# A change to a kernel

A Trainium2 kernel in Tile. Each change is traced through the code before it is run; then its result is given, and at the end why.

## The inputs

From the reference program:

~~~python
D_MODEL = 2048
BATCH = 1
SEQ = 256
DEPTH = 2
CHUNK = 64
N_A_LAYERS = DEPTH // 2
N_B_LAYERS = DEPTH - N_A_LAYERS
RWKV_HEAD = 64
RWKV_HEADS = D_MODEL // RWKV_HEAD
DECAY_LORA = 96
AAA_LORA = 96
MV_LORA = 64
GATE_LORA = 256
N_MIX = 6
LNX_EPS = 1e-5 * RWKV_HEAD
FOX_HEAD = 128
FOX_HEADS = D_MODEL // FOX_HEAD
Q_BLOCK = 128
D_FF = 4 * D_MODEL
RMS_EPS = 1e-6
kernel_name = "rwkv7_fox_yoco_hybrid"
_drawn_inputs = setup_inputs
def setup_inputs(seed: int = 0) -> dict:
    key = jax.random.key(seed)
    ks = iter(jax.random.split(key, 40))
    D = D_MODEL
    nrm = lambda shape, scale: jax.random.normal(next(ks), shape, jnp.float32) * scale
    unif = lambda shape, lo, hi: jax.random.uniform(next(ks), shape, jnp.float32, lo, hi)
    na, nb = N_A_LAYERS, N_B_LAYERS
    return {
        "x": nrm((BATCH, SEQ, D), 1.0),
        "mix_norm": 1.0 + nrm((DEPTH, D), 0.02),
        "ffn_norm": 1.0 + nrm((DEPTH, D), 0.02),
        "final_norm": 1.0 + nrm((D,), 0.02),
        "rwkv_x_mix": unif((na, N_MIX, D), 0.0, 1.0),
        "rwkv_w_rkv": nrm((na, 3, D, D), D ** -0.5),
        "rwkv_w0": unif((na, D), -6.0, -1.0),
        "rwkv_w1": nrm((na, D, DECAY_LORA), D ** -0.5),
        "rwkv_w2": nrm((na, DECAY_LORA, D), 0.5 * DECAY_LORA ** -0.5),
        "rwkv_a0": nrm((na, D), 0.1),
        "rwkv_a1": nrm((na, D, AAA_LORA), D ** -0.5),
        "rwkv_a2": nrm((na, AAA_LORA, D), AAA_LORA ** -0.5),
        "rwkv_v0": nrm((na - 1, D), 0.1),
        "rwkv_v1": nrm((na - 1, D, MV_LORA), D ** -0.5),
        "rwkv_v2": nrm((na - 1, MV_LORA, D), MV_LORA ** -0.5),
        "rwkv_g1": nrm((na, D, GATE_LORA), D ** -0.5),
        "rwkv_g2": nrm((na, GATE_LORA, D), GATE_LORA ** -0.5),
        "rwkv_k_k": 0.85 + nrm((na, D), 0.02),
        "rwkv_k_a": 1.0 + nrm((na, D), 0.02),
        "rwkv_r_k": nrm((na, RWKV_HEADS, RWKV_HEAD), 0.1),
        "rwkv_lnx_w": 1.0 + nrm((na, D), 0.02),
        "rwkv_lnx_b": nrm((na, D), 0.02),
        "rwkv_w_o": nrm((na, D, D), D ** -0.5),
        "kv_norm": 1.0 + nrm((D,), 0.02),
        "w_kvf": nrm((D, 2 * D + FOX_HEADS), D ** -0.5),
        "b_f": nrm((FOX_HEADS,), 0.1),
        "fox_w_q": nrm((nb, D, D), D ** -0.5),
        "fox_w_o": nrm((nb, D, D), D ** -0.5),
        "mlp_w_up": nrm((DEPTH, D, D_FF), D ** -0.5),
        "mlp_w_down": nrm((DEPTH, D_FF, D), D_FF ** -0.5),
    }
def setup_inputs(seed=0):
    import zlib
    import numpy as np
    out = dict(_drawn_inputs(seed))
    spreads = {}
    factors = {'final_norm': 25.468,
     'rwkv_w1': 4.344,
     'rwkv_w2': 4.286,
     'rwkv_k_k': 17.761,
     'rwkv_k_a': 4.313,
     'rwkv_lnx_w': 5.174,
     'rwkv_lnx_b': 4.873,
     'kv_norm': 16.942,
     'b_f': 2.721,
     'ffn_norm': 2.735}
    for name, (base, spread) in spreads.items():
        noise = np.random.default_rng([zlib.crc32(name.encode()), seed]).standard_normal(out[name].shape)
        drawn = base * np.exp(spread * noise) if base else spread * noise
        out[name] = __import__('jax').numpy.asarray(drawn.astype(out[name].dtype))
    for name, factor in factors.items():
        out[name] = (out[name] * factor).astype(out[name].dtype)
    return out
~~~

## The kernel

This version passes the check below. Parts that the changes do not touch are left out, as marked.

~~~python
import math
from contextlib import ExitStack
import numpy as np
import concourse.bass as bass
import concourse.tile as tile
from concourse import mybir
from concourse._compat import with_exitstack
F32 = mybir.dt.float32
F32R = mybir.dt.float32r
F16 = mybir.dt.float16
AF = mybir.ActivationFunctionType
ALU = mybir.AluOpType
PSUM = bass.MemoryType.PSUM
DRAM = bass.MemoryType.DRAM
P = 128
T = 256
D = 2048
KT = D // P
FF = 4 * D
CH = 64
NCH = T // CH
NPAIR = D // P
HEADS = 16
LN_EPS = 1e-5 * 64
RMS_EPS = 1e-6
CDEC = math.exp(-0.5)
NEG = -1.0e30
WK, WRAW, WSP = 4, 3, 3
# ... lines 29 to 35 stand in the diff
    for k, n in d.items():
        r[k] = (o, n)
        o += n
    return r, o
C32_OFF, C32_N = _offsets(C32)
C16_OFF, C16_N = _offsets(C16)
def shape_constants():
    p = np.arange(P)
    q = p % CH
# ... lines 45 to 51 stand in the diff
    c["scan"] = np.tile((np.arange(T) % CH != 0)[None, :], (P, 1))
    c["causal"] = np.where(p[None, :] <= p[:, None], 0.0, NEG)
    a32 = np.concatenate([np.asarray(c[k], np.float32) for k in C32], axis=1)
    e = {}
    for s in range(6):
        b = 1 << s
        m = half & (q[:, None] // (2 * b) == q[None, :] // (2 * b)) & (q[:, None] // b % 2 == 1) \
            & (q[None, :] // b % 2 == 0)
        f = np.eye(P) - m
        e[f"ib{s}"] = np.concatenate([f[0:CH, 0:CH], f[CH:P, CH:P]], axis=0)
        if s == 0:
            e["ib0t"] = np.concatenate([f[0:CH, 0:CH].T, f[CH:P, CH:P].T], axis=0)
    e["ids"] = np.concatenate([np.eye(CH), np.eye(CH)], axis=0)
    a16 = np.concatenate([np.asarray(e[k], np.float16) for k in C16], axis=1)
# ... lines 66 to 74 stand in the diff
}
SHARE_A = {"h": 3, "l": 3}
SHARE_B = {"h": 8, "l": 5}
PLAN_A = {
    "mr": (3.117, 3.255), "gk2": (2.804, 3.767), "prep5": (4.812, 5.199), "gk3": (3.779, 4.774), "gk0": (0.018, 1.0),
    "lw": (1.301, 1.351), "prep1": (2.24, 2.752), "prep7": (5.997, 6.874), "prep3": (3.133, 3.994),
    "prep6": (5.44, 5.729), "la": (-0.073, 0.944), "mv": (5.546, 6.186), "mk": (-0.011, 0.967),
    "prep0": (1.549, 2.333), "prep4": (3.923, 4.327), "prep2": (2.968, 3.282), "lg": (3.551, 4.149),
    "h": (-0.438, 0.641), "gate": (5.522, 6.28), "gk1": (2.069, 2.581), "inv0": (5.268, 6.426), "gr0": (3.9, 4.8),
    "gr1": (4.8, 5.5), "gr2": (5.5, 6.222), "gr3": (6.294, 6.9),
# ... lines 85 to 93 left out
AFTER = {"gate": ["lg"], "mv": [f"gk{g}" for g in range(4)], "mr": [],
         "wo2": ["rec5"], "wo3": ["rec5"], "wo0": ["wo2", "wo3"], "wo1": ["wo2", "wo3"]}
AFTER.update({f"prep{u}": [f"gk{u // 2}", "lw", "la"] for u in range(8)})
# ... lines 97 to 99 left out
def trunk_kernel(ctx: ExitStack, tc: tile.TileContext, xin, vecs, bfv, c32, c16, w_rkv, w1, w2, a1, a2, g1, g2,
                 w_o, w_kvf, fox_q, fox_o, w_up, w_down, out):
    nc = tc.nc
    mm = nc.tensor.matmul
    act = nc.scalar.activation
    V = nc.vector
    G = nc.gpsimd
    dma = nc.sync.dma_start
    ldma = nc.sync.dma_start
    sdma = nc.sync.dma_start
    nc.scalar.preload_act_table_set("natural_log_exp_and_others")
    cpool = ctx.enter_context(tc.tile_pool(name="const", bufs=1))
    wraw = ctx.enter_context(tc.tile_pool(name="wraw", bufs=4))
    wsp = ctx.enter_context(tc.tile_pool(name="wsp", bufs=5))
    big = ctx.enter_context(tc.tile_pool(name="big", bufs=1))
    psm = ctx.enter_context(tc.tile_pool(name="psm", bufs=4, space=PSUM))
    pss = ctx.enter_context(tc.tile_pool(name="pss", bufs=4, space=PSUM))
    dpool = ctx.enter_context(tc.tile_pool(name="scratch", bufs=1, space=DRAM))
    opA = big.tile([P, KT, 2, T], F32R, name="opA")
    opB = big.tile([P, KT, 2, T], F32R, name="opB")
# ... lines 120 to 126 stand in the diff
    dma(vec, vecs)
    k32 = cpool.tile([P, C32_N], F32, name="k32")
    dma(k32, c32)
    k16 = cpool.tile([P, C16_N], F16, name="k16")
    dma(k16, c16)
    bf = cpool.tile([HEADS, 1], F32, name="bf")
    dma(bf, bfv)
    ones = cpool.tile([P, P], F32, name="ones")
    G.memset(ones, 1.0)
    eps_r = cpool.tile([P, 1], F32, name="eps_r")
    G.memset(eps_r, RMS_EPS)
    eps_l = cpool.tile([P, 1], F32, name="eps_l")
    G.memset(eps_l, LN_EPS)
    negv = cpool.tile([P, 2 * KT], F32, name="negv")
    def C(n):
        o, m = (C32_OFF[n] if n in C32_OFF else C16_OFF[n])
        return (k32 if n in C32_OFF else k16)[:, o:o + m]
    def vcol(n, k):
        i = VIX[n] * KT + k
        return vec[:, i:i + 1]
    V.tensor_scalar(negv[:, 0:KT], vec[:, VIX["w0"] * KT:VIX["w0"] * KT + KT], -1.0, None, op0=ALU.mult)
    V.tensor_scalar(negv[:, KT:2 * KT], vec[:, VIX["a0"] * KT:VIX["a0"] * KT + KT], -1.0, None, op0=ALU.mult)
    def cp(n, o, i):
        if ENG[n] == "S":
            nc.scalar.copy(o, i)
        else:
            (V if ENG[n] == "V" else G).tensor_copy(o, i)
    def tt(n, o, a, b, op):
        (V if ENG[n] == "V" else G).tensor_tensor(o, a, b, op=op)
    def side(name):
        return pss.tile([P, 512], F32, tag="side", name=name)
    def bcast(ap, n):
        return ap[:, None, :].to_broadcast([ap.shape[0], n, ap.shape[1]])
    share = {"n": 0, "h": 0, "l": 0}
    def load_split(src, p, nk, n, per=1, wraw=wraw, wsp=wsp):
# ... lines 162 to 164 left out
        for k in range(0, nk, per):
# ... lines 166 to 172 left out
            (G if share["l"] and c % share["l"] == 0 else V).tensor_tensor(
# ... lines 174 to 176 left out
    def mm3(ps, wh, wl, xh, xl, first, last, bank_first=True):
        mm(ps, wh, xh, start=first and bank_first, stop=False, skip_group_check=True)
        mm(ps, wh, xl, start=False, stop=False, skip_group_check=True)
        mm(ps, wl, xh, start=False, stop=last, skip_group_check=True)
    def gemm_steps(w, col, xh, xl, evac, ks=None, ps=None, ready=None):
        ks = list(range(KT)) if ks is None else list(ks)
        if ps is None:
            ps = []
        fresh = not ps
        if fresh:
            ps += [psm.tile([P, 2, T], F32, tag="mm", name="mm") for _ in range(2)]
        for k0 in ks[::2]:
            hl = load_split(w[k0 * P:(k0 + 2) * P, col:col + 512].rearrange("(k p) n -> p k n", p=P), P, 2, 512)
            for kk in range(2):
                k = k0 + kk
                assert ready is None or ready(k)
                h, lo = hl[kk]
                for m in range(4):
                    mm3(ps[m // 2][:, m % 2, :], h[:, m * P:(m + 1) * P], lo[:, m * P:(m + 1) * P],
                        xh[:, k, :], xl[:, k, :], k == ks[0] and fresh, k == KT - 1, m % 2 == 0)
                yield
        if evac is not None:
# ... lines 199 to 201 left out
    def gemm_wide(w, col, x, name, pool, wpools, evac):
        wide["n"] += 1
        ps = [(psm if wide["n"] % 2 else pss).tile([P, 512], F32, tag="mm" if wide["n"] % 2 else "side", name="mmw")
              for _ in range(4)]
        for k0 in range(0, KT, WK):
            hl = load_split(w[k0 * P:(k0 + WK) * P, col:col + 512].rearrange("(k p) n -> p k n", p=P), P, WK, 512, 2,
                            *wpools)
            for kk in range(WK):
                k = k0 + kk
                h, lo = hl[kk]
                for m in range(4):
                    mm(ps[m], h[:, m * P:(m + 1) * P], x[:, k].rearrange("p h t -> p (h t)"), start=k == 0, stop=False,
                       skip_group_check=True)
                    mm(ps[m][:, 0:T], lo[:, m * P:(m + 1) * P], x[:, k, 0, :], start=False, stop=k == KT - 1,
                       skip_group_check=True)
# ... lines 217 to 223 left out
        for _ in gemm_steps(*args, **kw):
            pass
    def play(plan, streams, finished):
        order = sorted((b + (e - b) * (j + 0.5) / (streams[n][1] + 1), i, n)
                       for i, (n, (b, e)) in enumerate(plan.items()) for j in range(streams[n][1] + 1))
        for _, _, n in order:
            if n not in finished:
                assert all(m in finished for m in AFTER.get(n, ())), n
                if next(streams[n][0], finished) is finished:
                    finished.add(n)
# ... lines 234 to 243 left out
    def chain(*gens):
        for g in gens:
            yield from g
    class Norm:
        def __init__(self, pool, name):
            self.pool, self.name = pool, name
            self.acc = pool.tile([P, 2, T], F32, tag="nacc", name="nacc")
            self.first, self.tail = True, []
        def add(self, kp, last=False):
            xs = xT[:, 2 * kp:2 * kp + 2, :]
            if last:
                self.tail.append(self.pool.tile([P, 2, T], F32, tag="nsq", name="nsq"))
                act(self.tail[-1], xs, AF.Square)
            elif self.first:
                act(self.acc, xs, AF.Square)
                self.first = False
            else:
                sq = self.pool.tile([P, 2, T], F32, tag="nsq", name="nsq")
                act(sq, xs, AF.Square)
                G.tensor_tensor(self.acc, self.acc, sq, op=ALU.add)
        def ln(self):
            ps = side("nps")[:, 0:T]
            parts = [self.acc[:, 0, :], self.acc[:, 1, :]]
            if self.tail:
                a, b = self.tail
                V.tensor_tensor(a, a, b, op=ALU.add)
                V.tensor_tensor(a[:, 0, :], a[:, 0, :], a[:, 1, :], op=ALU.add)
                parts.append(a[:, 0, :])
            for j, t in enumerate(parts):
                mm(ps, ones, t, start=j == 0, stop=j == len(parts) - 1)
            self.l = self.pool.tile([P, T], F32, tag="nln", name="nln")
            act(self.l, ps, AF.Ln, bias=eps_r, scale=1.0 / D)
        def power(self, e, tag, scale=None):
            r = self.pool.tile([P, T], F32, tag=tag, name=tag)
            act(r, self.l, AF.Exp, scale=e)
            if scale is not None:
                V.tensor_scalar(r, r, scale, None, op0=ALU.mult)
            return r
    def operand(gain, kp, oh, ol):
        for k in (2 * kp, 2 * kp + 1):
            act(oh[:, k, :], xT[:, k, :], AF.Copy, scale=vcol(gain, k))
            V.scalar_tensor_tensor(ol[:, k, :], xT[:, k, :], vcol(gain, k), oh[:, k, :].bitcast(F32),
                                   op0=ALU.mult, op1=ALU.subtract)
    def split(src, oh, ol, gp=False):
        nc.scalar.copy(oh, src)
        (G if gp else V).tensor_tensor(ol, src, oh.bitcast(F32), op=ALU.subtract)
    def mlp(layer, norm, pool, wpools, a, b, final):
        r2 = None
        for c in range(FF // D):
            for g in range(4):
                def up_evac(i, t, g=g):
                    act(t, t, AF.Relu)
                    s = pool.tile([P, 2, T], F32, tag="ms", name="ms", bufs=3)
                    G.tensor_tensor(s, t, t, op=ALU.mult)
                    k = 4 * g + 2 * i
                    split(s, b[:, k:k + 2, 0, :], b[:, k:k + 2, 1, :])
                gemm_wide(w_up[layer], c * D + g * 512, a, "mt", pool, wpools, up_evac)
                if r2 is None:
                    norm.ln()
                    r2 = norm.power(-1.0, "nr2")
            for g in range(4):
                def down_evac(i, t, g=g, c=c):
                    k = 4 * g + 2 * i
                    V.tensor_tensor(t, t, bcast(r2, 2), op=ALU.mult)
                    xs = xT[:, k:k + 2, :]
                    end = c == FF // D - 1
                    (V if end and g == 3 else G).tensor_tensor(xs, xs, t, op=ALU.add)
                    if end:
                        final(2 * g + i)
                gemm_wide(w_down[layer, c * D:(c + 1) * D, :], g * 512, b, "mt", pool, wpools, down_evac)
    HA, HB = slice(0, 64), slice(64, 128)
# ... lines 315 to 323 stand in the diff
    def c3(t):
        return t.rearrange("p (c t) -> p c t", c=NCH)
    def c8(t):
        if len(t.shape) == 3:
            return t.rearrange("p q (c t) -> p (q c) t", c=NCH)
        return t.rearrange("p q c t -> p (q c) t")
    evpool = ctx.enter_context(tc.tile_pool(name="evac", bufs=2))
    def evac_copy(t, b, ps):
        cp(f"ev{b}", t, ps)
    def spill_evac(dst, g):
        def ev(b, ps):
            t = evpool.tile([P, 2, T], F32, tag="ev", name="ev")
            evac_copy(t, b, ps)
            sdma(dst[2 * g + b], fl(t))
        return ev
    ipctx, ppctx = ExitStack(), ExitStack()
    ip = ipctx.enter_context(tc.tile_pool(name="inv", bufs=1, reuse_waits="tile"))
    pp = ppctx.enter_context(tc.tile_pool(name="proj", bufs=1, reuse_waits="tile"))
    hT = pp.tile([P, KT, T + 1], F32, name="hT")
    dT = xT
    G.memset(hT[:, :, 0:1], 0.0)
    gh = pp.tile([P, 2, T], F32, name="gh")
    rs = gh[:, 0, :]
# ... lines 347 to 356 stand in the diff
    def on(n):
        return lambda k: k % MIX[n][0] < MIX[n][1]
    def h_d(k):
        V.scalar_tensor_tensor(hT[:, k, 1:], xT[:, k, :], vcol("mix0", k), rs, op0=ALU.mult, op1=ALU.mult)
        (V if on("h")(k) else G).tensor_tensor(dT[:, k, :], hT[:, k, 0:T], hT[:, k, 1:], op=ALU.subtract)
    def h_steps():
        for k in range(KT):
            h_d(k)
            mixed["h"] = k + 1
            yield
    def mix(n, k, fast):
        assert k < mixed["h"]
        xs = pp.tile([P, T], F32, tag="xs", name="xs", bufs=3)
        if fast:
            V.scalar_tensor_tensor(xs, dT[:, k, :], vcol(f"xm{n}", k), hT[:, k, 1:], op0=ALU.mult, op1=ALU.add)
        else:
            act(xs, dT[:, k, :], AF.Copy, scale=vcol(f"xm{n}", k))
            G.tensor_tensor(xs, xs, hT[:, k, 1:], op=ALU.add)
        return xs
    def mix_steps(n, oh, ol, fast):
        for k in range(KT):
            split(mix(n, k, fast(k)), oh[:, k, :], ol[:, k, :], ENG["mixl"] == "G")
            mixed[n] = k + 1
            yield
    def lora_in(n, w, rank, nk, fast, done):
        nm = (rank + P - 1) // P
        ps = side("lps").rearrange("p (m t) -> p m t", m=2)
        for k0 in range(0, KT, nk):
            raw = wraw.tile([P, nk, rank], F32, tag="wr", name="wr")
            dma(raw, w[k0 * P:(k0 + nk) * P, :].rearrange("(k p) n -> p k n", p=P))
            for kk in range(nk):
                k = k0 + kk
                xs = mix(n, k, fast(k))
                for m in range(nm):
                    c0, c1 = m * P, min(rank, (m + 1) * P)
                    mm(ps[0:c1 - c0, m, :], raw[:, kk, c0:c1], xs, start=k == 0 and m == 0, stop=k == KT - 1,
                       skip_group_check=True)
                yield
        done(ps)
    def sigmoid_tail(o, e):
        act(e, e, AF.Ln, bias=ones[0:e.shape[0], 0:1])
        act(o, e, AF.Exp, scale=-1.0)
    th = pp.tile([96, T], F32, name="th")
    ah = pp.tile([96, T], F32, name="ah")
    def w_done(ps):
        act(th, ps[0:96, 0, :], AF.Exp, scale=-2.0)
        sigmoid_tail(th, th)
        V.tensor_scalar(th, th, 2.0, -1.0, op0=ALU.mult, op1=ALU.add)
    def a_done(ps):
        nc.scalar.copy(ah, ps[0:96, 0, :])
    def g_done(ps):
        act(gh, ps, AF.Exp, scale=-1.0)
        sigmoid_tail(gh, gh)
    def gate_steps():
        for g in range(4):
            raw = wraw.tile([P, 2, 512], F32, tag="wr", name="wr")
            dma(raw, g2[:, 512 * g:512 * g + 512].rearrange("(k p) n -> p k n", p=P))
            ev = spill_evac(s_g, g)
            for b in range(2):
                ps = psm.tile([P, 2, T], F32, tag="mm", name="mmg")
                for m in range(2):
                    c = (2 * b + m) * P
                    for kk in range(2):
                        mm(ps[:, m, :], raw[:, kk, c:c + P], gh[:, kk, :], start=kk == 0 and m == 0, stop=kk == 1,
                           skip_group_check=True)
                ev(b, ps)
                yield
    onesr = cpool.tile([P, P], F32R, name="onesr")
    V.tensor_copy(onesr, C("onesbd"))
    def head_sum(name, pool, x):
        h = pool.tile([P, 2 * T], F32R, tag="hsh", name="hsh", bufs=1)
        lo = pool.tile([P, 2 * T], F32R, tag="hsl", name="hsl", bufs=1)
        cp(name + "h", h, fl(x))
        tt(name + "l", lo, fl(x), h.bitcast(F32), ALU.subtract)
        ps = side(name)
        mm(ps, onesr, h, start=True, stop=False)
        mm(ps, onesr, lo, start=False, stop=True)
        return ps
    kraw = {}
    def k_evac(g):
        def ev(b, ps):
            t = pp.tile([P, 2, T], F32, tag="kr", name="kr", bufs=4)
# ... lines 439 to 443 left out
    def prep_steps(u):
        p0 = 2 * u
        if u % 2 == 0:
            g = u // 2
            for n, w in (("w", w2), ("a", a2)):
                wa[n] = pp.tile([96, 512], F32, tag=f"{n}2", name=f"{n}2", bufs=1)
                dma(wa[n], w[:, 512 * g:512 * g + 512])
        def tmp(tag, bufs=1):
            return pp.tile([P, 2, T], F32, tag=tag, name=tag, bufs=bufs)
        cs, a = tmp("cs"), tmp("ka")
        kr = kraw[u]
        kk, sq = tmp("kkk"), tmp("ksq")
        for q in range(2):
            act(kk[:, q, :], kr[:, q, :], AF.Copy, scale=vcol("kk", p0 + q))
        act(sq, kk, AF.Square)
        ss = head_sum("kss", pp, sq)
        V.tensor_scalar(fl(sq), ss, 1e-24, None, op0=ALU.max)
        yield
        for w, x, bias, dst in ((wa["w"], th, 0, cs), (wa["a"], ah, KT, a)):
            ps = side("lo2").rearrange("p (m t) -> p m t", m=2)
            for m in range(2):
                c = (2 * (u % 2) + m) * P
                mm(ps[:, m, :], w[:, c:c + P], x, start=m == 0, stop=True, skip_group_check=True)
            for m in range(2):
                i = bias + p0 + m
                act(dst[:, m, :], ps[:, m, :], AF.Exp, scale=-1.0, bias=negv[:, i:i + 1])
            sigmoid_tail(dst, dst)
            yield
        act(sq, sq, AF.Ln)
        act(sq, sq, AF.Exp, scale=-0.5)
        tt("kkn", kk, kk, sq, ALU.mult)
        for m in range(2):
            V.tensor_tensor_scan(cs[:, m, :], C("scan"), cs[:, m, :], 0.0, op0=ALU.mult, op1=ALU.add)
        yield
        e1 = pp.tile([P, 2 * NCH, CH + 1], F32, tag="ke", name="ke")
        G.memset(e1[:, :, 0:1], 1.0)
        act(e1[:, :, 1:CH + 1], c8(cs), AF.Exp, scale=-CDEC)
        cp("wcc", WC[:, p0:p0 + 2, :], e1[:, :, CH].rearrange("p (q c) -> p q c", q=2))
        sdma(s_e3[u].rearrange("p (c t) -> p c t", t=CH), e1[:, :, 1:CH + 1])
        e2 = cs
        act(e2, cs, AF.Exp, scale=CDEC)
        k2 = tmp("kk2")
        for q in range(2):
            V.tensor_scalar(k2[:, q, :], a[:, q, :], -1.0, vcol("ka", p0 + q), op0=ALU.add, op1=ALU.mult)
        V.scalar_tensor_tensor(k2, k2, 1.0, kr, op0=ALU.add, op1=ALU.mult)
        sdma(s_k2[u], fl(k2))
        yield
        at = sq
# ... lines 492 to 501 stand in the diff
        def t16(tag, bufs=2):
            return ip.tile([P, 8, CH], F16, tag=tag, name=tag, bufs=bufs)
        def quad(ps, lhs, rhs, start=True):
            for c in range(8):
                for hs in (HA, HB):
                    mm(ps[hs, c, :], lhs[hs, c, :], rhs[hs, c, :] if len(rhs.shape) == 3 else rhs[hs], start=start,
                       stop=True, skip_group_check=True)
        def prod(lhs, rhs, name):
            ps = side(name).rearrange("p (c t) -> p c t", t=CH)
# ... lines 511 to 535 stand in the diff
        cl, chh, X, Y = t16("cl"), t16("chh"), t16("X"), t16("Y")
        tt("chh", chh, bh, bcast(C("ids"), 8), ALU.add)
        V.tensor_tensor(X, prod(chh, C("ids"), "i0"), bcast(C("ib0"), 8), op=ALU.mult)
        tt("y0", Y, chh, bcast(C("ib0t"), 8), ALU.mult)
        yield
        tt("cl", cl, cn, bh, ALU.subtract)
        for s in range(1, 6):
            t1 = t16("t1")
            V.tensor_tensor(t1, prod(chh, X, "i1"), bcast(C(f"ib{s}"), 8), op=ALU.mult)
            yield
            xp, yp = prod(Y, t1, "i2"), prod(t1, Y, "i3")
            X, Y = t16("X"), t16("Y")
            cp("xc", X, xp)
            cp("yc", Y, yp)
            yield
        ps = side("i4").rearrange("p (c t) -> p c t", t=CH)
        for c in range(8):
            for first, lhs in ((True, chh), (False, cl)):
                for hs in (HA, HB):
                    mm(ps[hs, c, :], lhs[hs, c, :], X[hs, c, :], start=first, stop=not first, skip_group_check=True)
        t1 = t16("t1")
        V.tensor_tensor(t1, bcast(C("ids"), 8), ps, op=ALU.subtract)
        yield
        ps = prod(t1, Y, "i5")
        Yf = ip.tile([P, 8, CH], F32, tag="cn", name="Yf", bufs=2)
# ... lines 561 to 567 stand in the diff
        return gemm_steps(w_rkv[0], 512 * g, opAH, opAL, spill_evac(s_r, g), ready=lambda k: k < mixed[0])
    def gv(g):
        return gemm_steps(w_rkv[2], 512 * g, opBH, opBL, spill_evac(s_v, g), ready=lambda k: k < mixed[2])
    streams = {"h": (h_steps(), KT), "mk": (mix_steps(1, opBH, opBL, on("k")), KT), "mr": (mix_steps(0, opAH, opAL, on("r")), KT),
               "mv": (mix_steps(2, opBH, opBL, on("v")), KT), "lw": (lora_in(3, w1, 96, 8, on("w"), w_done), KT),
               "la": (lora_in(4, a1, 96, 8, on("a"), a_done), KT), "lg": (lora_in(5, g1, 256, 4, on("g"), g_done), KT),
               "gate": (gate_steps(), 8)}
    for g in range(4):
        streams[f"gk{g}"], streams[f"gr{g}"], streams[f"gv{g}"] = (gk(g), KT), (gr(g), KT), (gv(g), KT)
    for u in range(U):
        streams[f"prep{u}"], streams[f"inv{u}"] = (prep_steps(u), PREP), (inv_steps(u), INV)
    share.update(SHARE_A)
    play(PLAN_A, streams, finished)
# ... lines 581 to 693 stand in the diff
        V.tensor_scalar(st, st, 1.0 / 64, None, op0=ALU.mult)
        tt("ctr", y3, y3, st[:, :, None].to_broadcast([P, 8, CH]), ALU.subtract)
        sq = rp.tile([P, 8, CH], F32, tag="hsh", name="ysq", bufs=1)
        act(sq, y3, AF.Square)
        var = rp.tile([P, 8], F32, tag="var", name="var")
        V.tensor_reduce(var, sq, axis=mybir.AxisListType.X, op=ALU.add)
# ... lines 700 to 724 stand in the diff
            xr = mp.tile([P, 2, T], F32, tag="mt", name="xr", bufs=3)
            ldma(xr, xsrc[:, 2 * kp:2 * kp + 2, :])
            if g >= 2:
                part = mp.tile([P, 2, T], F32, tag="ms", name="part", bufs=3)
                ldma(fl(part), s_p[kp])
                G.tensor_tensor(xr, xr, part, op=ALU.add)
            V.tensor_tensor(xT[:, 2 * kp:2 * kp + 2, :], ps, xr, op=ALU.add)
            norm.add(kp)
            operand("ffn0", kp, opBH, opBL)
        return o_evac
    po = [[], []]
    for u in range(U):
        streams[f"rec{u}"] = (rec_steps(u), REC)
    for i in range(2):
        streams[f"wo{i}"] = (gemm_steps(w_o, 512 * i, opAH, opAL, None, range(0, 12), po[i]), 12)
        streams[f"wo{2 + i}"] = (gemm_steps(w_o, 1024 + 512 * i, opAH, opAL, spill_evac(s_p, 2 + i), range(0, 12)), 12)
# ... lines 741 to 748 left out
    def after0(kp):
        norm2.add(kp)
        operand("kvn", kp, opBH, opBL)
    with tc.tile_pool(name="mraw0", bufs=WRAW, reuse_waits="tile") as mr, \
            tc.tile_pool(name="msp0", bufs=WSP, reuse_waits="tile") as ms, \
            tc.tile_pool(name="mlp0", bufs=2, reuse_waits="tile") as mp:
        for g in range(4):
            gemm_group(w_o, 512 * g, opAH, opAL, o_evac_for(g), range(12, 16), po[g] if g < 2 else None)
# ... lines 757 to 759 left out
    with tc.tile_pool(name="fox", bufs=2, reuse_waits="tile") as fp:
# ... lines 761 to 763 left out
        hl = load_split(w_kvf[:, 2 * D:2 * D + HEADS].rearrange("(k p) n -> p k n", p=P), P, KT, HEADS, KT)
        zp = side("zp")[0:HEADS, 0:T]
        for k in range(KT):
            mm3(zp, *hl[k], opBH[:, k, :], opBL[:, k, :], k == 0, k == KT - 1)
# ... lines 768 to 771 left out
        V.tensor_tensor(z, zp, rkv[0:HEADS, :], op=ALU.mult)
        V.tensor_scalar(z, z, bf, None, op0=ALU.add)
        V.tensor_scalar(za, z, -1.0, None, op0=ALU.mult)
        V.tensor_tensor(za, z, za, op=ALU.max)
        act(za, za, AF.Exp, scale=-1.0)
        act(za, za, AF.Ln, bias=ones[0:HEADS, 0:1])
        V.scalar_tensor_tensor(z, z, 0.0, za, op0=ALU.min, op1=ALU.subtract)
        V.memset(za, 1.0)
        cum = fp.tile([HEADS, T], F32, name="cum", bufs=1)
        V.tensor_tensor_scan(cum, za, z, 0.0, op0=ALU.mult, op1=ALU.add)
        ctp = side("ctp")
        for b in range(2):
            nc.tensor.transpose(ctp[:, b * HEADS:(b + 1) * HEADS], cum[:, b * P:(b + 1) * P],
                                C("ident")[0:HEADS, 0:HEADS])
        V.tensor_copy(cT.rearrange("p b h -> p (b h)"), ctp[:, 0:2 * HEADS])
        dma(s_c, cum)
        for g in range(4):
            def k_ev(b, ps, g=g):
                m = 4 * g + 2 * b
                V.tensor_tensor(kT[:, m:m + 2, :], ps, bcast(rkv, 2), op=ALU.mult)
            gemm_group(w_kvf, 512 * g, opBH, opBL, k_ev)
        rT = fp.tile([P, 2], F32, name="rT", bufs=1)
        rps = side("rT")
        for i in range(2):
            nc.tensor.transpose(rps[:, i * P:(i + 1) * P], rkv[:, i * P:(i + 1) * P], C("ident"))
        V.tensor_copy(rT, rps.rearrange("p (i n) -> p i n", n=P)[:, 0:2, 0])
        for g in range(4):
            ps = [psm.tile([P, 512], F32, tag="mm", name="mmv") for _ in range(2)]
            for k0 in range(0, KT, 2):
                c = D + 512 * g
                hl = load_split(w_kvf[k0 * P:(k0 + 2) * P, c:c + 512].rearrange("(k p) n -> p k n", p=P), P, 2, 512)
                for kk in range(2):
                    k = k0 + kk
                    for i in range(2):
                        t = slice(i * P, (i + 1) * P)
                        mm(ps[i], opBH[:, k, t], hl[kk][0], start=k == 0, stop=False)
                        mm(ps[i], opBL[:, k, t], hl[kk][0], start=False, stop=False)
                        mm(ps[i], opBH[:, k, t], hl[kk][1], start=False, stop=k == KT - 1)
# ... lines 810 to 815 left out
        def head_steps(h):
# ... lines 817 to 819 left out
            G.tensor_tensor(csb[:, 0:P], csb[:, P:2 * P], C("causal"), op=ALU.subtract)
            G.tensor_tensor(csb[:, 2 * P:3 * P], csb[:, 2 * P:3 * P], C("causal"), op=ALU.subtract)
            sp = side("sp")
# ... lines 823 to 843 left out
                nc.tensor.transpose(tp[:, i * P:(i + 1) * P], lg[:, i * P:(i + 1) * P], C("ident"))
# ... lines 845 to 874 left out
        for g in range(4):
            def fo_evac(b, ps, g=g):
                kp = 2 * g + b
                xs = xT[:, 2 * kp:2 * kp + 2, :]
# ... lines 879 to 886 left out
    with tc.tile_pool(name="mlp1", bufs=2, reuse_waits="tile") as mp, \
            tc.tile_pool(name="mraw1", bufs=WRAW, reuse_waits="tile") as mr, \
            tc.tile_pool(name="msp1", bufs=WSP, reuse_waits="tile") as ms:
# ... lines 890 to 897 left out
        for kp in range(KT // 2):
            xs = xT[:, 2 * kp:2 * kp + 2, :]
# ... lines 900 to 945 left out
~~~

## The check

Each version is built for the chip and then run in the instruction-level simulator with its race detector on. The run must end, and the outputs must be finite and agree with the reference within bounds. A version can fail by a data race, a semaphore race, a deadlock, NaN or inf, wrong values, a read of memory that it has not written, or a refusal by the build. The simulator fills memory that was never written with NaN and refuses most reads of bytes that still belong to an earlier tile. Tile gives a tile its slot at its first write; tiles of one tag take their slots in the order in which the code first writes them, while other ready work may be reordered; a deadlock over slots is found when the kernel is built.

## Change 1, to the kernel above

~~~diff
--- before.py
+++ after.py
@@ -29,7 +29,7 @@
 VEC = ["mix0", "mix1", "ffn0", "ffn1", "fin", "kvn", "xm0", "xm1", "xm2", "xm3", "xm4", "xm5",
        "w0", "a0", "kk", "ka", "rk", "lnw", "lnb"]
 VIX = {n: i for i, n in enumerate(VEC)}
-C32 = {"ident": 128, "mle": 64, "mlt": 64, "nmlt": 64, "onesbd": 128, "scan": 256, "causal": 128}
+C32 = {"ident": 128, "mle": 64, "mgt": 64, "nmlt": 64, "onesbd": 128, "scan": 256, "causal": 128}
 C16 = {"ib0t": 64, "ids": 64, "ib0": 64, "ib1": 64, "ib2": 64, "ib3": 64, "ib4": 64, "ib5": 64}
 def _offsets(d):
     o, r = 0, {}
@@ -45,7 +45,7 @@
     c = {}
     c["ident"] = np.eye(P)
     c["mle"] = (q[:, None] <= np.arange(CH)[None, :])
-    c["mlt"] = (q[:, None] < np.arange(CH)[None, :])
+    c["mgt"] = (q[:, None] > np.arange(CH)[None, :])
     c["nmlt"] = -(q[:, None] < np.arange(CH)[None, :]).astype(np.float32)
     half = (p[:, None] // CH == p[None, :] // CH)
     c["onesbd"] = half
@@ -66,9 +66,9 @@
     return np.ascontiguousarray(a32), np.ascontiguousarray(a16)
 ENG = {
     "kssh": "S", "kssl": "V", "bsh": "S", "bsl": "V", "ev0": "S", "ev1": "V", "mixl": "V", "kkn": "G", "wcc": "G",
-    "kka": "V", "bka": "G", "bkb": "V", "bh": "S", "chh": "V", "cl": "G", "y0": "G", "yc": "S", "xc": "S", "ra": "G",
-    "vt": "S", "bks": "G", "bkt": "S", "sw": "V", "zt": "V", "ua": "S", "ub": "S", "yt": "V", "ctr": "V", "yea": "G",
-    "yeb": "V", "ybv": "V", "ygt": "G",
+    "kka": "V", "bka": "G", "bkb": "V", "bh": "S", "chh": "V", "cl": "G", "y0": "G", "yc": "S", "xc": "S", "ra": "V", "dg": "V", "at": "S", "pa": "S", "pz": "S", "bt": "S", "kt": "S", "u0": "S", "s0": "S", "y0": "S", "yn": "V",
+    "vt": "S", "ctr": "V",
+    "ybv": "V", "ygt": "G",
 }
 MIX = {
     "h": (2, 0), "k": (2, 2), "r": (2, 2), "v": (3, 1), "w": (3, 3), "a": (2, 0), "g": (3, 3),
@@ -120,7 +120,7 @@
     opAH, opAL, opBH, opBL = opA[:, :, 0, :], opA[:, :, 1, :], opB[:, :, 0, :], opB[:, :, 1, :]
     xT = big.tile([P, KT, T], F32, name="xT")
     xsrc = xin.rearrange("(k p) t -> p k t", p=P)
-    XG = ((0, 5), (5, 10), (10, 14), (14, 16))
+    XG = ((0, 4), (4, 8), (8, 12), (12, 16))
     for k0, k1 in XG:
         dma(xT[:, k0:k1, :], xsrc[:, k0:k1, :])
     vec = cpool.tile([P, len(VEC) * KT], F32, name="vec")
@@ -315,9 +315,8 @@
     U = NPAIR // 2
     def scratch(name, w=2 * T):
         return dpool.tile([U, P, w], F32, name=name)
-    s_r, s_v, s_g, s_k2, s_e3, s_at, s_y, s_zk, s_p = (scratch(f"s_{n}")
-                                                 for n in ("r", "v", "g", "k2", "e3", "at", "y", "zk", "p"))
-    s_bk = scratch("s_bk", 2 * NCH * P)
+    s_r, s_v, s_g, s_k2, s_e3, s_at, s_b, s_k, s_y, s_p = (
+        scratch(f"s_{n}") for n in ("r", "v", "g", "k2", "e3", "at", "b", "k", "y", "p"))
     WC = cpool.tile([P, NPAIR, NCH], F32, name="WC")
     def fl(t):
         return t.rearrange("p a b -> p (a b)") if len(t.shape) == 3 else t.rearrange("p a b c -> p (a b c)")
@@ -347,10 +346,12 @@
     ps = side("hps")[:, 0:T]
     for i, (k0, k1) in enumerate(XG):
         sq = hT[:, k0:k1, 1:]
-        act(sq, xT[:, k0:k1, :], AF.Square)
-        part = pp.tile([P, T], F32, tag="xs", name="part", bufs=3)
-        V.tensor_reduce(part, sq.rearrange("p k t -> p t k"), axis=mybir.AxisListType.X, op=ALU.add)
-        mm(ps, ones, part, start=i == 0, stop=i == 3)
+        if i % 2 == 0:
+            act(sq, xT[:, k0:k1, :], AF.Square)
+        else:
+            V.tensor_tensor(sq, xT[:, k0:k1, :], xT[:, k0:k1, :], op=ALU.mult)
+        for k in range(k0, k1):
+            mm(ps, ones, hT[:, k, 1:], start=k == 0, stop=k == KT - 1)
     act(rs, ps, AF.Ln, bias=eps_r, scale=1.0 / D)
     act(rs, rs, AF.Exp, scale=-0.5)
     mixed = {"h": 0, 0: 0, 1: 0, 2: 0}
@@ -492,10 +493,10 @@
         V.scalar_tensor_tensor(c8(at), c8(kk), -1.0, e1[:, :, 0:CH], op0=ALU.mult, op1=ALU.mult)
         sdma(s_at[u], fl(at))
         tt("kka", kk, kk, a, ALU.mult)
-        bk = pp.tile([P, 2, NCH, P], F32, tag="bk", name="bk")
-        tt("bka", c8(bk[:, :, :, 64:128]), c8(k2), c8(e2), ALU.mult)
-        tt("bkb", c8(bk[:, :, :, 0:64]), c8(kk), c8(e2), ALU.mult)
-        sdma(s_bk[u], fl(bk))
+        for n, x, dst in (("bkb", kk, s_b), ("bka", k2, s_k)):
+            t = tmp("bk", 2)
+            tt(n, t, x, e2, ALU.mult)
+            sdma(dst[u], fl(t))
         yield
     PREP = 6
     def inv_steps(u):
@@ -511,25 +512,14 @@
             quad(ps, lhs, rhs)
             return ps
         AT = ip.tile([P, 8, CH], F32, tag="AT", name="AT")
-        BK = ip.tile([P, 8, P], F32, tag="BKi", name="BKi")
+        Bt = ip.tile([P, 8, CH], F32, tag="Bt", name="Bt")
         ldma(AT.rearrange("p c t -> p (c t)"), s_at[u])
-        ldma(BK.rearrange("p c t -> p (c t)"), s_bk[u])
-        yield
-        gb = side("g1b").rearrange("p (c t) -> p c t", t=CH)
-        gk = side("g1k").rearrange("p (c t) -> p c t", t=CH)
-        for c in range(8):
-            for hs in (HA, HB):
-                mm(gb[hs, c, :], BK[hs, c, 0:64], AT[hs, c, :], start=True, stop=True, skip_group_check=True)
-            for hs, ho in ((HA, HB), (HB, HA)):
-                mm(gk[ho, c, :], BK[hs, c, 64:128], AT[hs, c, :], start=True, stop=True, skip_group_check=True)
-            if c == 3:
-                yield
+        ldma(Bt.rearrange("p c t -> p (c t)"), s_b[u])
+        yield
+        ga = side("g1").rearrange("p (c t) -> p c t", t=CH)
+        quad(ga, Bt, AT)
         cn = ip.tile([P, 8, CH], F32, tag="cn", name="cn", bufs=2)
-        V.tensor_tensor(cn, gb, bcast(C("nmlt"), 8), op=ALU.mult)
-        yield
-        zk = ip.tile([P, 8, CH], F32, tag="zk", name="zk")
-        V.tensor_tensor(zk, gk, bcast(C("mlt"), 8), op=ALU.mult)
-        sdma(s_zk[u], zk.rearrange("p c t -> p (c t)"))
+        V.tensor_tensor(cn, ga, bcast(C("nmlt"), 8), op=ALU.mult)
         bh = t16("bh")
         cp("bh", bh, cn)
         yield
@@ -561,7 +551,7 @@
         V.tensor_tensor(Yf, Y, ps, op=ALU.add)
         sdma(s_y[u], Yf.rearrange("p c t -> p (c t)"))
         yield
-    INV = 17
+    INV = 15
     def gk(g):
         return gemm_steps(w_rkv[1], 512 * g, opBH, opBL, k_evac(g), ready=lambda k: k < mixed[1])
     def gr(g):
@@ -581,113 +571,118 @@
     ppctx.close()
     rpctx = ExitStack()
     rp = rpctx.enter_context(tc.tile_pool(name="rec", bufs=2, reuse_waits="tile"))
-    ye = rp.tile([P, 8, P], F32, name="ye", bufs=1)
-    G.memset(ye, 0.0)
     def rec_steps(u):
         p0 = 2 * u
-        RA = xT[:, 8 * (u % 2):8 * (u % 2) + 8, :].rearrange("p (q c) t -> p q c t", q=2)
-        BK = rp.tile([P, 2, NCH, P], F32, tag="BK", name="BK", bufs=1)
-        L2 = rp.tile([P, 2, NCH, T], F32, tag="L2", name="L2", bufs=1)
-        Yf = rp.tile([P, 2, NCH, CH], F32, tag="yf", name="yf", bufs=2)
-        Tt = rp.tile([P, 2, NCH, 2, CH], F32, tag="Tt", name="Tt", bufs=2)
+        I2 = ((HA, HB, C("ident")[HA, 0:64]), (HB, HA, C("ident")[HB, 64:128]))
+        def t64(name, bufs=2):
+            return rp.tile([P, 8, CH], F32, tag=name, name=name, bufs=bufs)
+        def c64(name):
+            return side(name).rearrange("p (c t) -> p c t", t=CH)
         def ld(tag, s, bufs=1):
             t = rp.tile([P, 2, T], F32, tag=tag, name=tag, bufs=bufs)
             ldma(fl(t), s[u])
             return t
-        ve = rp.tile([P, 2 * T + CH], F32, tag="v", name="v", bufs=1)
-        v = ve[:, CH:]
-        ldma(v, s_v[u])
-        ldma(ve[:, 0:CH], s_v[u][:, 2 * T - CH:])
-        bks = s_bk[u].rearrange("p (c x y) -> p c x y", x=2, y=CH)
-        ldma(c8(BK[HA]), bks[HA].rearrange("p c x y -> p c (x y)"))
+        def q(dst, lhs, rhs, start=True):
+            mm(dst, lhs, rhs, start=start, stop=True, skip_group_check=True)
+        mats = xT[:, 8 * (u % 2):8 * (u % 2) + 8, :].rearrange("p (x c) t -> p x (c t)", x=4)
+        mats = mats.rearrange("p x (c t) -> p x c t", t=CH)
+        bT, kT_, gb, gk = (mats[:, i] for i in range(4))
+        a8, b8, k8, yf = (c8(ld(n, s)) for n, s in (("a", s_at), ("b", s_b), ("k", s_k), ("yf", s_y)))
+        v = ld("v", s_v)
+        r, e3, k2 = ld("r", s_r), ld("e3", s_e3), ld("k2", s_k2)
+        gt = ld("gt", s_g)
+        yield
+        ra, dg = t64("ra"), t64("dg")
+        tt("ra", ra, c8(r), c8(e3), ALU.mult)
+        tt("dg", dg, bcast(C("ids"), 8), WC[:, p0:p0 + 2, :].rearrange("p q c -> p (q c)")[:, :, None]
+           .to_broadcast([P, 8, CH]), ALU.mult)
+        zp, ap = c64("zkt"), c64("at")
+        for c in range(8):
+            for hs, _, i in I2:
+                q(zp[hs, c, :], a8[hs, c, :], k8[hs, c, :])
+                q(ap[hs, c, :], a8[hs, c, :], i)
+        zkT, aT = t64("zkT", 1), t64("aT", 1)
+        V.tensor_tensor(zkT, zp, bcast(C("mgt"), 8), op=ALU.mult)
+        cp("at", aT, ap)
+        yield
+        ap, zp = c64("pa"), c64("pz")
+        for c in range(8):
+            for hs, ho, _ in I2:
+                q(ap[hs, c, :], aT[hs, c, :], yf[hs, c, :])
+                q(zp[ho, c, :], zkT[hs, c, :], yf[hs, c, :])
+        aY, zY = t64("aY"), t64("zY", 1)
+        cp("pa", aY, ap)
+        cp("pz", zY, zp)
+        yield
+        vp, gbp, gkp = c64("vt"), c64("g2b"), c64("g2k")
+        v8, vT = c8(v), t64("vT", 1)
+        for c in range(8):
+            for hs, ho, i in I2:
+                q(vp[ho, c, :], v8[hs, c, :], i)
+        cp("vt", vT, vp)
+        for c in range(8):
+            for hs, ho, _ in I2:
+                q(gbp[hs, c, :], b8[hs, c, :], ra[hs, c, :])
+                q(gkp[ho, c, :], k8[hs, c, :], ra[hs, c, :])
+        V.tensor_tensor(gb, gbp, bcast(C("mle"), 8), op=ALU.mult)
+        V.tensor_tensor(gk, gkp, bcast(C("mle"), 8), op=ALU.mult)
+        yield
+        bp, kp = c64("bt"), c64("kt")
+        for c in range(8):
+            for hs, ho, _ in I2:
+                q(bp[hs, c, :], b8[hs, c, :], dg[hs, c, :])
+                q(kp[ho, c, :], k8[hs, c, :], dg[hs, c, :])
+        cp("bt", bT, bp)
+        cp("kt", kT_, kp)
+        yield
         for i in range(2):
-            ldma(c8(BK[HB, :, :, i * CH:(i + 1) * CH]), bks[HB, :, 1 - i, :])
-        r, e3, k2 = ld("r", s_r), ld("e3", s_e3), ld("k2", s_k2)
-        sat, szk = (s[u].rearrange("p (c t) -> p c t", t=CH) for s in (s_at, s_zk))
-        ldma(c8(RA)[HA, :, 0:64], sat[HA])
-        ldma(c8(RA)[HB, :, 0:64], szk[HB])
-        ldma(c8(RA)[HA, :, 192:256], szk[HA])
-        ldma(c8(RA)[HB, :, 192:256], sat[HB])
-        ldma(fl(Yf), s_y[u])
-        gt = ld("gt", s_g)
-        if u < 2:
-            G.memset(c8(RA[HA, :, :, 128:192]), 0.0)
-            G.memset(c8(RA[HB, :, :, 64:128]), 0.0)
-        G.memset(Tt[HA, :, 0, 0, :], 0.0)
-        G.memset(Tt[HB, :, 0, 1, :], 0.0)
-        yield
-        tt("ra", c8(RA[HA, :, :, 64:128]), c8(r[HA]), c8(e3[HA]), ALU.mult)
-        tt("ra", c8(RA[HB, :, :, 128:192]), c8(r[HB]), c8(e3[HB]), ALU.mult)
-        Tf = Tt.rearrange("p q c h n -> p (q c) h n")
-        for q in range(2):
-            vt = c3(side("vt"))
-            for c in range(NCH):
-                w = (4 * q + c) * CH
-                nc.tensor.transpose(vt[:, c, :], ve[:, w:w + 2 * CH], C("ident"))
-            cp("vt", Tt[HB, q, :, 0, :], vt[HB, :, 0:64])
-            if q == 0:
-                cp("vt", Tf[HA, 0:3, 1, :], vt[HA, 1:4, 64:128])
-                cp("vt", Tf[HA, 7, 1, :], vt[HA, 0, 64:128])
-            else:
-                cp("vt", Tf[HA, 3:7, 1, :], vt[HA, :, 64:128])
-            yield
-        ga, gb = (side(n).rearrange("p (c t) -> p c t", t=CH) for n in ("g2a", "g2b"))
-        B8, R8, L8 = c8(BK), c8(RA), c8(L2)
+            V.scalar_tensor_tensor(k2[:, i, :], r[:, i, :], vcol("rk", p0 + i), k2[:, i, :], op0=ALU.mult, op1=ALU.mult)
+        bs = head_sum("bs", rp, k2)
+        bv = rp.tile([P, 2 * T], F32, tag="bv", name="bv", bufs=2)
+        V.tensor_tensor(bv, bs, fl(v), op=ALU.mult)
+        yield
+        u0p, s0p, y0p = c64("u0"), c64("s0"), c64("y0")
         for c in range(8):
-            mm(ga[:, c, :], B8[HA, c, :], R8[HA, c, 64:128], start=True, stop=True, skip_group_check=True)
-            mm(gb[:, c, :], B8[HB, c, :], R8[HB, c, 128:192], start=True, stop=True, skip_group_check=True)
-        V.tensor_tensor(L8[:, :, 64:128], ga, bcast(C("mle"), 8), op=ALU.mult)
-        yield
-        V.tensor_tensor(L8[:, :, 128:192], gb, bcast(C("mle"), 8), op=ALU.mult)
-        for q in range(2):
-            tt("bks", BK[:, q], BK[:, q], WC[:, p0 + q, :, None].to_broadcast([P, NCH, P]), ALU.mult)
-        yield
-        for q in range(2):
-            bkt = c3(side("bkt"))
-            for c in range(NCH):
-                nc.tensor.transpose(bkt[:, c, :], BK[:, q, c, :], C("ident"))
-            cp("bkt", L2[:, q].rearrange("p c (x y) -> p c x y", x=4)[:, :, 0::3, :],
-                           bkt.rearrange("p c (x y) -> p c x y", x=2))
-            yield
-        for q in range(2):
-            V.scalar_tensor_tensor(k2[:, q, :], r[:, q, :], vcol("rk", p0 + q), k2[:, q, :], op0=ALU.mult, op1=ALU.mult)
-        bs = head_sum("bs", rp, k2)
-        bv = rp.tile([P, 2, T], F32, tag="bv", name="bv", bufs=1)
-        V.tensor_tensor(fl(bv), bs, v, op=ALU.mult)
-        yield
+            for hs, ho, _ in I2:
+                for dst, lhs in ((u0p, zY), (s0p, kT_), (y0p, gk)):
+                    q(dst[hs, c, :], lhs[ho, c, :], vT[ho, c, :])
+        U, s0, y0 = t64("U"), t64("s0", 1), t64("y0", 1)
+        cp("u0", U, u0p)
+        cp("s0", s0, s0p)
+        cp("y0", y0, y0p)
+        yield
+        S = t64("S")
+        for c in range(NCH):
+            last = c == NCH - 1
+            bank = side("us")[:, 0:256].rearrange("p (x q n) -> p x q n", x=2, q=2)
+            up, sp = bank[:, 0], bank[:, 1]
+            U2, S2, s2 = (t.rearrange("p (q c) n -> p q c n", q=2) for t in (U, S, s0))
+            if c:
+                for j in range(2):
+                    for hs, _, _ in I2:
+                        q(up[hs, j, :], aY[hs, 4 * j + c, :], S[hs, 4 * j + c, :], j == 0)
+                V.tensor_tensor(U2[:, :, c, :], up, U2[:, :, c, :], op=ALU.add)
+                if not last:
+                    for j in range(2):
+                        for hs, _, _ in I2:
+                            q(sp[hs, j, :], dg[hs, 4 * j + c, :], S[hs, 4 * j + c, :], False)
+                yield
+            if not last:
+                for j in range(2):
+                    for hs, _, _ in I2:
+                        q(sp[hs, j, :], bT[hs, 4 * j + c, :], U[hs, 4 * j + c, :], not c and j == 0)
+                V.tensor_tensor(S2[:, :, c + 1, :], sp, s2[:, :, c, :], op=ALU.add)
+                yield
+        yp = c64("yps")
+        for c in range(8):
+            for hs, _, _ in I2:
+                q(yp[hs, c, :], gb[hs, c, :], U[hs, c, :])
+            if c % 4:
+                for hs, _, _ in I2:
+                    q(yp[hs, c, :], ra[hs, c, :], S[hs, c, :], False)
         yt = rp.tile([P, 2, NCH, CH], F32, tag="yt", name="yt", bufs=1)
-        def halves(dst, lhs, ca, cb, start):
-            for q in range(2):
-                for h, col in ((0, ca), (1, cb)):
-                    hs = HA if (col // CH) % 2 == 0 else HB
-                    mm(dst[hs, q, :], lhs[:, q, c, col:col + CH], Tt[:, q, c, h, :], start=start and q == 0,
-                       stop=True, skip_group_check=True)
-        for c in range(NCH):
-            zt = rp.tile([P, 2, CH], F32, tag="zt", name="zt", bufs=2)
-            bank = side("zyus").rearrange("p (x q n) -> p x q n", x=4, q=2)
-            zp, yp, up, sp = (bank[:, i] for i in range(4))
-            halves(zp, RA, 0, 192, True)
-            halves(yp, RA, 64, 128, False)
-            if c < NCH - 1:
-                sw = rp.tile([P, 2, P], F32, tag="sw", name="sw", bufs=1)
-                tt("sw", sw, Tt[:, :, c].rearrange("p q h v -> p q (h v)"),
-                   WC[:, p0:p0 + 2, c:c + 1].to_broadcast([P, 2, P]), ALU.mult)
-            cp("zt", zt, zp)
-            yield
-            for q in range(2):
-                for hs in (HA, HB):
-                    mm(up[hs, q, :], Yf[hs, q, c, :], zt[hs, q, :], start=False, stop=True, skip_group_check=True)
-            cp("ua", Tt[HA, :, c, 0, :], up[HA])
-            cp("ub", Tt[HB, :, c, 1, :], up[HB])
-            yield
-            if c < NCH - 1:
-                halves(sp, L2, 0, 192, False)
-            halves(yp, L2, 64, 128, False)
-            if c < NCH - 1:
-                for h, hs in enumerate((HA, HB)):
-                    V.tensor_tensor(Tt[hs, :, c + 1, h, :], sp[hs], sw[hs, :, 64 * h:64 * h + 64], op=ALU.add)
-            cp("yt", yt[:, :, c, :], yp)
-            yield
+        V.tensor_tensor(yt.rearrange("p q c v -> p (q c) v"), yp, y0, op=ALU.add)
+        yield
         y3 = yt.rearrange("p q c v -> p (q c) v")
         st = rp.tile([P, 8], F32, tag="st", name="st")
         V.tensor_reduce(st, y3, axis=mybir.AxisListType.X, op=ALU.add)
@@ -700,25 +695,22 @@
         yield
         act(var, var, AF.Ln, bias=eps_l, scale=1.0 / 64)
         act(var, var, AF.Exp, scale=-0.5)
-        vb = var[:, :, None].to_broadcast([P, 8, CH])
-        tt("yea", ye[HB, :, 0:64], y3[HB], vb[HB], ALU.mult)
-        tt("yeb", ye[HA, :, 64:128], y3[HA], vb[HA], ALU.mult)
-        yield
-        for q in range(2):
-            p = p0 + q
-            yp = c3(side("yp"))
-            for c in range(NCH):
-                nc.tensor.transpose(yp[:, c, :], ye[:, 4 * q + c, :], C("ident"))
-            y = rp.tile([P, NCH, CH], F32, tag="y", name="y", bufs=2)
-            lw, lb = vcol("lnw", p), vcol("lnb", p)
-            act(y[HA], yp[HA, :, 64:128], AF.Identity, scale=lw[HA], bias=lb[HA])
-            act(y[HB], yp[HB, :, 0:64], AF.Identity, scale=lw[HB], bias=lb[HB])
-            yf = y.rearrange("p c t -> p (c t)")
-            tt("ybv", yf, yf, bv[:, q, :], ALU.add)
-            tt("ygt", yf, yf, gt[:, q, :], ALU.mult)
-            split(yf, opAH[:, p, :], opAL[:, p, :])
-            yield
-    REC = 24
+        tt("yn", y3, y3, var[:, :, None].to_broadcast([P, 8, CH]), ALU.mult)
+        yield
+        yp = c64("yp")
+        for c in range(8):
+            for hs, _, i in I2:
+                q(yp[hs, c, :], y3[hs, c, :], i)
+        y = rp.tile([P, 2, T], F32, tag="hsl", name="y", bufs=1)
+        for j in range(2):
+            act(y[:, j, :], yp[:, 4 * j:4 * j + 4, :].rearrange("p c t -> p (c t)"), AF.Identity,
+                scale=vcol("lnw", p0 + j), bias=vcol("lnb", p0 + j))
+        tt("ybv", fl(y), fl(y), bv, ALU.add)
+        yield
+        tt("ygt", fl(y), fl(y), fl(gt), ALU.mult)
+        split(y, opAH[:, p0:p0 + 2, :], opAL[:, p0:p0 + 2, :])
+        yield
+    REC = 19
     def o_evac_for(g):
         def o_evac(b, ps):
             kp = 2 * g + b
~~~

### Trace

1. Hunks in order.
- `C32` and `shape_constants`: `mlt` becomes `mgt` (`q > j`), same width 64.
- `ENG`: new keys; `"y0"` appears twice, first `"G"`, later `"S"`.
- `XG`: four groups of 4.
- Scratch: `s_zk` and `s_bk` are removed, `s_b` and `s_k` added, each [8, 128, 512].
- First norm: squares alternate between ScalarE and VectorE; 16 matmuls into `hps`.
- `prep_steps`: two tiles of tag `bk`, bufs 2, spilled to `s_b`, `s_k`.
- `inv_steps`: `Bt`, one bank `g1` via `quad`; `gk` and `zk` removed; `INV = 15`.
- `rec_steps`: rewritten with 64×64 matmuls, several of them with input rows `hs` and output partitions `ho`; `side` banks; views of `xT`.
- Tail of `rec_steps`: `yn`, identity matmuls, `y` in tag `hsl`; `REC = 19`.

2. `ENG`. The later entry wins, so `ENG["y0"] == "S"`. Does `tt("y0", Y, chh, ...)` in `inv_steps` break? `tt` picks `(V if ENG[n] == "V" else G)`, so it still goes to GpSimd, and `Y`, `chh`, `k16` are all SBUF. `cp("y0", y0, y0p)` goes to ScalarE, which may read PSUM. The other PSUM copies of `rec_steps`, `at, pa, pz, vt, bt, kt, u0, s0`, are all `"S"`. `dg, ra, yn, ybv` are `"V"`, and `ygt` is GpSimd on SBUF. Every key that is used exists.

3. First norm. `sq = hT[:, k0:k1, 1:]` is written for k 0..3, 4..7, 8..11 and 12..15 before `mm(ps, ones, hT[:, k, 1:], start=k == 0, stop=k == KT - 1)` reads it. That is one group with one start. `h_d` later overwrites `hT[:, k, 1:]` and needs `rs`, which follows the last matmul.

4. `prep_steps` and `inv_steps`. `s_b[u]` and `s_k[u]` are fully written as [128, 512]. `quad(ga, Bt, AT)` has input rows equal to output partitions: HA to HA, HB to HB. Each matmul stands alone, so `start=True` clears only bits that nobody adds to. Yields: load 1, `bh` 1, `X/Y` 1, five rounds of 2, `t1` 1, `Yf` 1, total 15, matching `INV`.

5. Yields of `rec_steps`. Seven come before the chunk loop. The loop gives c=0: 1, c=1: 2, c=2: 2, c=3: 1, total 6. Then `yt` 1, variance 1, `yn` 1, `ybv` 1, `split` 1. The sum 7+6+5 is 18, against `REC = 19`. `play` allots count+1 calls and skips finished streams (`if n not in finished`), so one spare call does no harm. The plan for the `rec` streams is in lines left out.

6. First reads. `mats` maps `xT[:, 8*(u%2):+8, :]` (8×256 = 2048 values) to four [8, 64] blocks. `bT`, `kT_`, `gb` and `gk` are each fully written from a full bank before they are read. `S[:, 0]` and `S[:, 4]` are never written. Are they read? The loop reads `S[hs, 4j+c]` only under `if c:`, and `yps` only under `if c % 4:`. `S2[:, :, c + 1]` is written for c=0..2, giving indices 1..3 and 5..7, exactly the ones read. The recurrence leaves `s0` chunk 3 unused.

7. Written-bits in `us`.
- c=0: the `sp` matmuls start with `not c and j == 0`, true on both halves; j=1 finds clear bits and overwrites.
- c=1: `up` j=0 starts on HA and HB and clears the bank. `up` j=1 and the `dg` matmul into `sp` overwrite, and the `bT` matmul adds.
- c=3: only `up` is written.
- In `yps`, chunk c starts, then `ra·S` adds before chunk c+1 clears.

All groups give the intended sums.

8. Row tiles and banks. The Trainium skill, page "TensorE: Matmul & The Clock Gate", takes the row tile from the operands' start partition and the column tile from the output's start partition. Matmuls in different row groups run concurrently. The Trainium skill, page "PSUM — Partial Sum Buffer", says different row tiles may not access one bank at once, and that two such writes into one bank × quadrant collide. Tile gives two TensorE instructions only queue order. Does any bank quadrant take writes from both row tiles?
- `zkt`, `at`: rows `hs`, output `hs`.
- `pa`: `hs` to `hs`.
- `pz`: `q(zp[ho, c, :], zkT[hs], yf[hs])`. Rows 0..63 always write partitions 64..127, and rows 64..127 always write 0..63.
- `vt`, `g2k`, `kt`: crossed in the same fixed way. `g2b`, `bt`: straight.
- `u0`, `s0`, `y0`: `dst[hs] <- lhs[ho], vT[ho]`, crossed, one bank each.
- `us`, `yps`, `yp`: straight only. The crossed terms arrive by VectorE adds from SBUF (`U`, `s0`, `y0`).

No bank mixes straight and crossed writes, so each quadrant has one row tile. A reused `side` slot is ordered through the readers of the earlier tile.

9. PSUM slots, tag `side`, bufs 4. Each step allocates at most three banks and reads them before its yield. The exception is `us`: for c=1,2 it stays live across one yield. In step `vt/g2b/g2k` the order of allocation equals the order of first write. In `u0/s0/y0` the first writes follow `(u0p, s0p, y0p)`. A held `us` is released by matmuls that are traced later. A second stream then has three slots rotating, and its tiles are released by readers traced in their own step. The removed `zyus` held a bank across two yields, so the peak does not grow.

10. SBUF tags across two interleaved streams. `a, b, k, yf, v, r, e3, k2, gt` have bufs 1. The load of `gt` for u+1 waits for `ygt` of u. Is that a cycle? The load sits on the sync queue, and `ygt` of u depends on no DMA issued after that load, since `rec` loads everything in its first step. `gt`'s first reader comes last. `y` shares `hsl` (bufs 1) and is live across the yield between `ybv` and `ygt`. A `head_sum` of u+1 traced in that gap waits for `split(y, ...)`, which needs nothing from u+1. `bv` now has bufs 2, because it lives to `ybv`.

11. Space of `rec`, at 2 KiB per [8, 64] f32. Loads 9×2 = 18. `ra, dg, aY, U, S, bv` 6×4 = 24. `zkT, aT, zY, vT, s0, y0, yt, hsh, hsl` 9×2 = 18. That is about 60 KiB. The old pool had `ye` 4, `BK` 4, `L2` 8, `yf` 4, `Tt` 8, `v` 2.25, loads 8, `zt` 1, `sw` 1, `bv` 2, `yt` 2, `hsh/hsl` 4, `y` 2, about 50 KiB. `proj` is closed first and its `hT` alone was 16 KiB. The total cannot be formed, but the growth looks covered.

12. Values.
- `zp[t, s] = a_t·k_s`, masked to t > s.
- `yf[t, t']` is used as the map from z to u, as in the old `mm(up, Yf, zt)`.
- `aY[d, t'] = Σ a[d,t] yf[t,t']` and `zY[s, t'] = Σ zkT[t,s] yf[t,t']`, so `U = zYᵀvT + aYᵀS`.
- `bT[t, d] = b[d,t]·W[d]` through the diagonal `dg`.
- `S' = W·S + bTᵀU + kT_ᵀvT`.
- `y = gbᵀU + gkᵀvT + raᵀS`, with `mle` giving s ≤ t. `mle` depends on `p % 64`, so it is also valid on the crossed `gk`.
- Heads: `zY`, `kT_`, `gk` and `vT` of head `hs` all lie on `ho`.
- Everything stays f32, and `split(y, ...)` has matching shapes [128, 2, 256].

13. Weighing. No certain fault was found. The riskiest new access is the crossed write `q(zp[ho, c, :], zkT[hs, c, :], yf[hs, c, :])` beside the straight `ap` write, and `ap, zp = c64("pa"), c64("pz")` closes it with separate banks. Remaining risks are a slot deadlock under the unprinted plan and SBUF space. The version is expected to pass.

Verdict before the run: it passes the check (chance of passing: 66 in 100).

### Result

The version passed the check.

## Why change 1 passed

A near version failed with a data race:

~~~text
PsumBankConflict: PSUM bank conflict (core 0): PE WRITE(usy_4978) and the earlier PE WRITE(usy_4978) both use PSUM bank 7, partitions 0-31, and nothing orders them: the earlier instruction is PE instruction #3794 and engine PE is only synchronized with PE instructions through #3718. PSUM collision: two Tensor Engine matmuls from different row tiles (stationary operands at SBUF partitions 64 and 0, tiling mode 64x64) write the same PSUM bank quadrant (partitions 0-63 and 0-63) without ordering. The PE array runs different row tiles of one tiling mode concurrently; on trn2 this is NRT error 1004 (PSUM_COLLISION) at 4 or more fp32 columns per matmul and silently wrong sums at 1-2 columns.
[cut]
~~~

From that version to this one (the hunks that bear on the fault; 4 others are left out):

~~~diff
--- before.py
+++ after.py
@@ -642,42 +642,46 @@
         V.tensor_tensor(bv, bs, fl(v), op=ALU.mult)
         yield
-        yt = rp.tile([P, 2, NCH, CH], F32, tag="yt", name="yt", bufs=2)
-        S = None
+        u0p, s0p, y0p = c64("u0"), c64("s0"), c64("y0")
+        for c in range(8):
+            for hs, ho, _ in I2:
+                for dst, lhs in ((u0p, zY), (s0p, kT_), (y0p, gk)):
+                    q(dst[hs, c, :], lhs[ho, c, :], vT[ho, c, :])
+        U, s0, y0 = t64("U"), t64("s0", 1), t64("y0", 1)
+        cp("u0", U, u0p)
+        cp("s0", s0, s0p)
+        cp("y0", y0, y0p)
+        yield
+        S = t64("S")
         for c in range(NCH):
             last = c == NCH - 1
-            bank = side("usy")[:, 0:384].rearrange("p (x q n) -> p x q n", x=3, q=2)
-            up, sp, yp = (bank[:, i] for i in range(3))
-            for j in range(2):
-                k = 4 * j + c
-                for hs, ho, _ in I2:
-                    first = j == 0
-                    q(up[ho, j, :], zY[hs, k, :], vT[hs, k, :], first)
-                    if not last:
-                        q(sp[ho, j, :], kT_[hs, k, :], vT[hs, k, :], False)
-                    q(yp[ho, j, :], gk[hs, k, :], vT[hs, k, :], False)
-            if S is not None:
+            bank = side("us")[:, 0:256].rearrange("p (x q n) -> p x q n", x=2, q=2)
+            up, sp = bank[:, 0], bank[:, 1]
+            U2, S2, s2 = (t.rearrange("p (q c) n -> p q c n", q=2) for t in (U, S, s0))
+            if c:
                 for j in range(2):
-                    k = 4 * j + c
                     for hs, _, _ in I2:
-                        q(up[hs, j, :], aY[hs, k, :], S[hs, j, :], False)
-                for j in range(2):
-                    k = 4 * j + c
-                    for hs, _, _ in I2:
-                        if not last:
-                            q(sp[hs, j, :], dg[hs, k, :], S[hs, j, :], False)
-                        q(yp[hs, j, :], ra[hs, k, :], S[hs, j, :], False)
-            ut = rp.tile([P, 2, CH], F32, tag="ut", name="ut", bufs=2)
-            cp("uc", ut, up)
-            yield
-            for lhs, dst in ((bT, sp), (gb, yp)):
-                if not (last and lhs is bT):
+                        q(up[hs, j, :], aY[hs, 4 * j + c, :], S[hs, 4 * j + c, :], j == 0)
+                V.tensor_tensor(U2[:, :, c, :], up, U2[:, :, c, :], op=ALU.add)
+                if not last:
                     for j in range(2):
                         for hs, _, _ in I2:
-                            q(dst[hs, j, :], lhs[hs, 4 * j + c, :], ut[hs, j, :], False)
+                            q(sp[hs, j, :], dg[hs, 4 * j + c, :], S[hs, 4 * j + c, :], False)
+                yield
             if not last:
-                S = rp.tile([P, 2, CH], F32, tag="S", name="S", bufs=2)
-                cp("sc", S, sp)
-            cp("yt", yt[:, :, c, :], yp)
-            yield
+                for j in range(2):
+                    for hs, _, _ in I2:
+                        q(sp[hs, j, :], bT[hs, 4 * j + c, :], U[hs, 4 * j + c, :], not c and j == 0)
+                V.tensor_tensor(S2[:, :, c + 1, :], sp, s2[:, :, c, :], op=ALU.add)
+                yield
+        yp = c64("yps")
+        for c in range(8):
+            for hs, _, _ in I2:
+                q(yp[hs, c, :], gb[hs, c, :], U[hs, c, :])
+            if c % 4:
+                for hs, _, _ in I2:
+                    q(yp[hs, c, :], ra[hs, c, :], S[hs, c, :], False)
+        yt = rp.tile([P, 2, NCH, CH], F32, tag="yt", name="yt", bufs=1)
+        V.tensor_tensor(yt.rearrange("p q c v -> p (q c) v"), yp, y0, op=ALU.add)
+        yield
         y3 = yt.rearrange("p q c v -> p (q c) v")
         st = rp.tile([P, 8], F32, tag="st", name="st")
~~~

The rule comes from the Trainium skill page "PSUM — Partial Sum Buffer", and the message agrees with it. Two TensorE writes from different row tiles of one tiling mode into one bank quadrant collide unless a wait or an explicit drain orders them.

The chunk recurrence is the place most exposed. Each of U, S and y sums a crossed term (`zY`, `kT_`, `gk` times `vT`, operands on `ho`) and straight terms (operands on `hs`).

The near version accumulated both kinds in `side("usy")`. `q(up[ho, j, :], zY[hs, k, :], vT[hs, k, :], first)` writes partitions 0-63 from row tile 64, and `q(up[hs, j, :], aY[hs, k, :], S[hs, j, :], False)` writes them from row tile 0. That matches "SBUF partitions 64 and 0" and "partitions 0-63 and 0-63". Both writes go to the one tile `usy_4978`. In that tile only crossed matmuls reach partitions 0-63 from row tile 64 and only straight ones reach them from row tile 0, so the pair is a crossed write and a straight write that follows it in the same chunk. The message does not say which of `up`, `sp` and `yp` each one writes.

This version moves the crossed terms into banks of their own with `u0p, s0p, y0p = c64("u0"), c64("s0"), c64("y0")`. There `q(dst[hs, c, :], lhs[ho, c, :], vT[ho, c, :])` gives each quadrant one row tile. The results are copied to SBUF and join through VectorE adds such as `V.tensor_tensor(S2[:, :, c + 1, :], sp, s2[:, :, c, :], op=ALU.add)`. `us` and `yps` take straight writes only. On the chip: not run.

The trace in hindsight. The forecast was right. Step 8 decided it: each bank is either all straight or all crossed, and the crossed terms join the results of `us` and `yps` through VectorE adds from SBUF. Step 13 ranked `pz` as the riskiest access, while the near run points at the recurrence bank that step 8 had closed.

Step 12's "Everything stays f32" is false: the `head_sum` tiles `h` and `lo` and `opA` are `F32R`, unchanged and harmless here. The counts hold: 15 yields, 18 yields against `REC = 19`, 60 against 50.25 KiB.

Steps 5, 9 and 10 rested on the unprinted `rec` plan, and step 11's "looks covered" was a guess. Step 9's "the peak does not grow" does not follow: the old `rec_steps` wrote at most two banks together (`g2a`, `g2b`), while the new one holds `u0`, `s0` and `y0` at once. A held `us` is also released only after the VectorE add into `S2` reads it, not by the later matmuls alone. The successful build settles both the slot deadlock and the space.

To carry over. When a change splits matmuls into 64-row tiles on partition halves, list for each PSUM bank which operand start partition writes each output half. A half written from both row tiles in one tiling mode needs separate banks, or a wait or an explicit drain between the writes.
